# A change to a kernel

A Trainium2 kernel in Tile. Each change is traced through the code before it is run; then its result is given, and at the end why.

## The inputs

From the reference program:

~~~python
D_MODEL = 1024
BATCH = 1
SEQ = 1024
DEPTH = 1
PLE_DIM = 256
RMS_EPS = 1e-6
DN_HEADS = 4
DN_HEAD_DIM = 128
DN_WIDTH = DN_HEADS * DN_HEAD_DIM
DN_CONV = 4
DN_CHUNK = 64
SWA_Q_HEADS = 8
SWA_KV_HEADS = 2
SWA_HEAD_DIM = 64
SWA_WIDTH = SWA_Q_HEADS * SWA_HEAD_DIM
SWA_KV_WIDTH = SWA_KV_HEADS * SWA_HEAD_DIM
WINDOW = 128
ROPE_THETA = 500000.0
ROT_DIM = SWA_HEAD_DIM // 4
MIX_WIDTH = DN_WIDTH + SWA_WIDTH
IN_COLS = 3 * DN_WIDTH + DN_WIDTH + 2 * DN_HEADS + SWA_WIDTH + 2 * SWA_KV_WIDTH
PEER_HEADS = 8
PEER_N_KEYS = 128
PEER_EXPERTS = PEER_N_KEYS * PEER_N_KEYS
PEER_TOPK = 16
PEER_KEY_DIM = 128
PEER_QUERY_DIM = 2 * PEER_KEY_DIM
PEER_BLOCK = 128
kernel_name = "hybrid_deltanet_swa_peer_block"
_first_inputs = setup_inputs
_narrow_inputs = setup_inputs
~~~

The reference program's inputs, by name, type and shape:

~~~text
x: float32 [1, 1024, 1024]
p: float32 [1, 1, 1024, 256]
positions: int32 [1, 1024]
mix_norm: float32 [1, 1024]
w_in: float32 [1, 1024, 2824]
conv_w: float32 [1, 4, 1536]
dn_dt_bias: float32 [1, 4]
dn_a_log: float32 [1, 4]
dn_out_norm: float32 [1, 128]
attn_sinks: float32 [1, 8]
w_out: float32 [1, 1024, 1024]
ffn_norm: float32 [1, 1024]
peer_wq: float32 [1, 1024, 2048]
peer_keys: float32 [1, 8, 2, 128, 128]
peer_u: float32 [1, 16384, 1024]
peer_v: float32 [1, 16384, 1024]
ple_norm: float32 [1, 1024]
ple_gate: float32 [1, 1024, 1024]
ple_proj: float32 [1, 256, 1024]
final_norm: float32 [1024]
~~~

## The kernel

This version passes the check below. Parts that the changes do not touch are left out, as marked.

~~~python
from contextlib import ExitStack
import concourse.bass as bass
import concourse.tile as tile
from concourse import mybir
from concourse._compat import with_exitstack
F32 = mybir.dt.float32
F32R = mybir.dt.float32r
BF = mybir.dt.bfloat16
I32 = mybir.dt.int32
U32 = mybir.dt.uint32
AF = mybir.ActivationFunctionType
ALU = mybir.AluOpType
# ... lines 13 to 15 left out
P = 128
T = 1024
NBLK = 8
D = 1024
DK = 8
# ... lines 21 to 23 left out
GROUPS = [[0, 1], [2, 3], [4, 5], [6, 7]]
ABLK = [5, 6, 7]
BBLK = [0, 1, 2, 3, 4]
NA = len(ABLK)
GC = 4
# ... lines 29 to 31 left out
def _consts():
    import numpy as np
    r = np.arange(P)
    parts = [np.eye(P), r[:, None] <= r[None, :], r[:, None] > r[None, :], np.ones((P, P)),
             np.broadcast_to(r[None, :], (P, P)), r[None, :] > r[:, None]]
    for l in range(7):
# ... lines 38 to 40 left out
        parts.append(low if l == 0 else low.T[:, r % (2 * s) >= s])
# ... lines 42 to 50 left out
def block_kernel(ctx: ExitStack, tc, I, out, dbg=None):
    nc = tc.nc
    V, S, G, PE = nc.vector, nc.scalar, nc.gpsimd, nc.tensor
    NB = NBLK - NA
    NT = NB * P
    def copy(o, i, **k):
        return S.activation(o, i, AF.Copy, **k)
    def tt(o, a, b, op):
        return V.tensor_tensor(o, a, b, op)
    def stt(o, a, s, b, op0, op1, **k):
        return V.scalar_tensor_tensor(o, a, s, b, op0, op1, **k)
    def bc(ap, axis, n):
        u = ap.unsqueeze(axis)
        shape = list(u.shape)
        shape[axis] = n
        return u.to_broadcast(shape)
    cp = ctx.enter_context(tc.tile_pool(name="cp", bufs=1))
# ... lines 68 to 74 stand in the diff
    def bank(tag, shape=None):
        pool, n = banks[tag]
        t = pool.tile([P, 512], F32, tag=tag, name="bk_" + tag, bufs=n)
        if shape is None:
            return t
        n = 1
        for s in shape:
            n *= s
        v = t[:, :n]
        if len(shape) == 2:
            v = v.rearrange("p (a b) -> p a b", a=shape[0])
        return v
    cst = cp.tile([P, I["consts"].shape[1]], F32, name="cst")
    nc.sync.dma_start(cst, I["consts"])
    C = {n: cst[:, i * P:(i + 1) * P] for i, n in enumerate(CONSTS)}
    LV = cst[:, len(CONSTS) * P:len(CONSTS) * P + 384].rearrange("p (l k) -> p l k", l=6)
    sel = cst[:, len(CONSTS) * P + 384:]
    sel_b = cp.tile([P, 48], BF, name="sel_b")
    nc.vector.tensor_copy(sel_b, sel[:, 58:106])
    ident, UI, SL, ones, iota = (C[n] for n in ("ident", "ui", "sl", "ones", "iota"))
    def mm(o, l, r, start=True, stop=True):
        PE.matmul(o, l, r, start=start, stop=stop)
    def tr(o, i):
        PE.transpose(o, i, ident)
    def mm3(o, lh, ll, rh, rl, first, last):
        mm(o, lh, rh, first, False)
        mm(o, lh, rl, False, False)
        mm(o, ll, rh, False, last)
    x1d = dr.tile([NBLK, P, D], F32, name="x1d")
    h2d = dr.tile([max(NA, 1), P, D], F32, name="h2d")
    h2Td = [dr.tile([P, DK, NT], F32, name=f"h2Td{i}") for i in range(2)]
# ... lines 106 to 108 left out
    def rsqrt(pool, dst, src, scale, n):
# ... lines 110 to 112 left out
        V.tensor_scalar(v, src, scale, EPS, op0=ALU.mult, op1=ALU.add)
        V.tensor_scalar(i, v.bitcast(I32), 1, None, op0=ALU.logical_shift_right)
        V.tensor_scalar(i, i, -1.0, 1597463007.0, op0=ALU.mult, op1=ALU.add)
        y = i.bitcast(F32)
        for it in range(3):
            tt(t, y, y, ALU.mult)
            stt(t, t, -0.5, v, ALU.mult, ALU.mult)
            stt(dst if it == 2 else y, t, 1.5, y, ALU.add, ALU.mult)
    def transpose_split(tag, src, hi, lo, cols):
        for j in range(2):
            pt = bank(tag, [4, P])
            for i in range(4):
                tr(pt[:, i, :], src[:, (4 * j + i) * P:(4 * j + i + 1) * P])
            copy(hi[:, 4 * j:4 * j + 4, cols], pt)
            tt(lo[:, 4 * j:4 * j + 4, cols], pt, hi[:, 4 * j:4 * j + 4, cols], ALU.subtract)
    def split(raw, hi, lo):
        copy(hi, raw)
        tt(lo, raw, hi, ALU.subtract)
    qkvn = dr.tile([NBLK, P, 12, P], F32, name="qkvn")
    zcn = dr.tile([NBLK, P, 1280], F32, name="zcn")
    gall = cp.tile([P, NBLK, 4], F32, name="gall")
    ball = cp.tile([P, NBLK, 4], F32, name="ball")
    egall = cp.tile([P, 3, NBLK, 4], F32, name="egall")
    cos = cp.tile([P, NBLK, 8], F32, name="cos")
    sin = cp.tile([P, NBLK, 8], F32, name="sin")
    woc = [dr.tile([8, P, 4, 256], F32, name=f"woc{i}") for i in range(2)]
    wqc = [dr.tile([16, P, DK, P], F32, name=f"wqc{i}") for i in range(2)]
    wgc = [dr.tile([DK, P, D], F32, name=f"wgc{i}") for i in range(2)]
    prd = dr.tile([NBLK, P, D], F32, name="prd")
    def row(pool, key, n):
        t = pool.tile([P, n], F32, name=key)
        nc.sync.dma_start(t, I[key].partition_broadcast(P))
        return t
    def norm(pool, tag, xt, w, bufs):
        h = pool.tile([P, D], F32, tag=tag, name="h", bufs=bufs)
        ss = pool.tile([P, 1], F32, tag=tag + "ss", name="ss")
        S.activation(h, xt, AF.Square, accum_out=ss)
        rs = pool.tile([P, 1], F32, tag=tag + "rs", name="rs")
# ... lines 151 to 202 stand in the diff
                        for k in range(2):
                            ts_ = slice(b * P, (b + 1) * P)
# ... lines 205 to 382 stand in the diff
        nc.sync.dma_start(pi, I["pos"])
        pf = pool.tile([P, NBLK], F32, name="pos_f", bufs=1)
        V.tensor_copy(pf, pi)
        f = lambda nm: pool.tile([P, NBLK, 8], F32, tag=nm, name=nm, bufs=1)
        r, k, kl, t = f("rp_r"), f("rp_k"), f("rp_kl"), f("rp_t")
        kh = pool.tile([P, NBLK, 8], F32R, name="rp_kh", bufs=1)
        ki = pool.tile([P, NBLK, 8], I32, name="rp_ki", bufs=1)
        tt(r, bc(pf, 2, 8), bc(sel[:, 0:8], 1, NBLK), ALU.mult)
        import math
# ... lines 392 to 396 left out
        for i in range(5):
# ... lines 398 to 406 left out
            parts.append(float(q))
# ... lines 408 to 413 left out
        for c in parts:
            stt(r, kh.bitcast(F32), -c, r, ALU.mult, ALU.add)
            stt(r, kl, -c, r, ALU.mult, ALU.add)
        V.tensor_scalar(k, r, 1.0 / two_pi, 12582912.0, op0=ALU.mult, op1=ALU.add)
        V.tensor_scalar(k, k, -12582912.0, None, op0=ALU.add)
        for c in parts[:4]:
            stt(r, k, -c, r, ALU.mult, ALU.add)
        lim = 3.1415925
        V.tensor_scalar(t, r, lim, -lim, op0=ALU.min, op1=ALU.max)
        S.activation(sin, t, AF.Sin)
        V.tensor_scalar(r, r, math.pi / 2, None, op0=ALU.add)
        V.tensor_scalar(k, r, math.pi, None, op0=ALU.is_gt)
        for c in parts[:3]:
# ... lines 427 to 433 stand in the diff
        nc.sync.dma_start(qkv, qkv_d)
        zs = t4("zs")
        nc.sync.dma_start(zs.rearrange("p a b -> p (a b)"), zc_d[:, 0:512])
        sq = dn.tile([P, 8], F32, tag="sq", name="sq", bufs=2)
        junk = dn.tile([P, P], F32, tag="junk", name="junk", bufs=1)
        for i in range(8):
            S.activation(junk, qkv[:, i], AF.Square, accum_out=sq[:, i:i + 1])
        rq = dn.tile([P, 8], F32, tag="rq", name="rq", bufs=2)
        rsqrt(dn, rq, sq, 0.25, 8)
# ... lines 443 to 445 left out
        tt(cf[:, 0], rq[:, 0:4], eg[:, 0], ALU.mult)
        tt(cf[:, 1], rq[:, 4:8], eg[:, 1], ALU.mult)
        tt(cf[:, 2], rq[:, 4:8], eg[:, 0], ALU.mult)
        tt(cf[:, 2], cf[:, 2], beta, ALU.mult)
        V.tensor_scalar(cf[:, 3], beta, 0.5, None, op0=ALU.mult)
        def scaled(tag, base, col, bufs=1):
            t = t4(tag, bufs)
            for h in range(4):
                copy(t[:, h], qkv[:, base + h], scale=col[:, h:h + 1])
            return t
        def transposed(src, tag, bufs=1):
            p_ = bank("dn", [4, P])
            for h in range(4):
                tr(p_[:, h], src[:, h])
            t = t4(tag, bufs)
            copy(t, p_)
# ... lines 462 to 465 left out
        qT = transposed(qn, "qT")
# ... lines 467 to 502 left out
        for l in range(1, 7):
# ... lines 504 to 510 left out
            pq = bank("dn", [4, 64])
# ... lines 512 to 520 left out
            if l < 6:
                px = bank("dn", [4, P])
                for h in range(4):
                    tr(px[:, h], Y[:, h])
                X = t4("X")
                copy(X, px)
        pw = bank("dn", [4, P])
        for h in range(4):
            mm(pw[:, h], kb[:, h], Y[:, h])
        nw = t4("qT")
        copy(nw, pw, scale=-1.0)
        S0, S1 = dn_state[b % 2], dn_state[(b + 1) % 2]
        pv = bank("dn", [4, P])
        for h in range(4):
            mm(pv[:, h], Y[:, h], vb[:, h], True, False)
            mm(pv[:, h], nw[:, h], S0[:, h], False, True)
        vn = t4("nat", 2)
        copy(vn, pv)
        pS = bank("dn", [4, P])
        for h in range(4):
            mm(pS[:, h], kd[:, h], vn[:, h])
        for h in range(4):
            stt(S1[:, h], S0[:, h], eg[:, 2, h:h + 1], pS[:, h], ALU.mult, ALU.add)
        po = bank("dn", [4, P])
        for h in range(4):
            mm(po[:, h], qgT[:, h], S0[:, h], True, False)
            mm(po[:, h], aq[:, h], vn[:, h], False, True)
        so = dn.tile([P, 4], F32, tag="so", name="so", bufs=2)
        for h in range(4):
            S.activation(junk, po[:, h], AF.Square, accum_out=so[:, h:h + 1])
        ro = dn.tile([P, 4], F32, tag="ro", name="ro", bufs=2)
        rsqrt(dn, ro, so, 1.0 / P, 4)
        for h in range(4):
            stt(zs[:, h], po[:, h], ro[:, h:h + 1], zs[:, h], ALU.mult, ALU.mult)
        pt = bank("dn", [4, P])
        for h in range(4):
# ... lines 557 to 563 stand in the diff
        cb, sb = bc(cos[:, b], 1, 10), bc(sin[:, b], 1, 10)
        r = dn.tile([P, 4, 10, 8], F32, tag="rope", name="rope")
        tt(r[:, 0], x1, cb, ALU.mult)
        tt(r[:, 1], x2, sb, ALU.mult)
        tt(r[:, 2], x2, cb, ALU.mult)
        tt(r[:, 3], x1, sb, ALU.mult)
        tt(x1, r[:, 0], r[:, 1], ALU.subtract)
        tt(x2, r[:, 2], r[:, 3], ALU.add)
        pt = bank("sw", [4, P])
        for j in range(4):
            tr(pt[:, j], qk[:, 2 * j:2 * j + 2].rearrange("p a b -> p (a b)"))
        qT = dn.tile([P, 4, P], F32, tag="sqT", name="sqT")
        copy(qT, pt)
        pk = bank("sw", [P])
        tr(pk, qk[:, 8:10].rearrange("p a b -> p (a b)"))
        kz = dn.tile([P, 2, P], F32, tag="kz", name="kz", bufs=3)
        vz = dn.tile([P, 2, P], F32, tag="vz", name="vz", bufs=3)
        G.memset(kz, 0.0)
        G.memset(vz, 0.0)
        copy(kz[0:64, 0], pk[0:64])
        copy(kz[64:128, 1], pk[64:128])
        for kv in range(2):
            G.tensor_copy(vz[:, kv, 64 * kv:64 * kv + 64], qk[:, 10 + kv])
        prev = state.get("kv")
        s = dn.tile([P, 8, P], F32, tag="s", name="s")
        for j in range(4):
            p_ = bank("sw")
            pv = p_.rearrange("p (w k t) -> p w k t", w=2, k=2)
            for kv in range(2):
                mm(pv[:, 0, kv], qT[:, j], kz[:, kv])
                if prev is not None:
                    mm(pv[:, 1, kv], qT[:, j], prev[0][:, kv])
# ... lines 596 to 605 left out
        es = dn.tile([P, 8], F32, tag="es", name="es", bufs=2)
# ... lines 607 to 634 left out
    def first_topk(tk, sc, v, iu):
        V.max(out=v[:, 0:8], in_=sc)
        V.max_index(out=iu[:, 0:8], in_max=v[:, 0:8], in_values=sc)
        r = tk.tile([P, P], F32, tag="tkr", name="tkr", bufs=2)
        V.match_replace(out=r, in_to_replace=v[:, 0:8], in_values=sc, imm_value=NEG)
        V.max(out=v[:, 8:16], in_=r)
        V.max_index(out=iu[:, 8:16], in_max=v[:, 8:16], in_values=r)
    def topk(sm, tk, bg, b, v, iu):
# ... lines 643 to 668 left out
        for hh in range(2):
# ... lines 670 to 673 left out
            def summed(dst, x):
                tt(x[:, :, 0:8], x[:, :, 0:8], x[:, :, 8:16], ALU.add)
                tt(x[:, :, 0:4], x[:, :, 0:4], x[:, :, 4:8], ALU.add)
                tt(x[:, :, 0:2], x[:, :, 0:2], x[:, :, 2:4], ALU.add)
                tt(dst, x[:, :, 0], x[:, :, 1], ALU.add)
            def by_head(x):
                return x.rearrange("p (h k) a -> p h k a", h=4)
            tt(ge, bc(ps_, 2, 16), bc(sel_b[:, 0:16], 1, 64), ALU.is_ge)
            tt(by_head(t3), by_head(ge), bc(dx[:, 4 * hh:4 * hh + 4], 2, 16), ALU.mult)
            summed(i1[:, ks], t3)
            tt(t3, ge, bc(sel_b[:, 16:32], 1, 64), ALU.mult)
            st = tk.tile([P, 64], BF, tag="st", name="st")
            summed(st, t3)
            tt(st, ps_, st, ALU.subtract)
            tt(ge, bc(st, 2, 16), bc(sel_b[:, 32:48], 1, 64), ALU.is_equal)
            tt(by_head(t3), by_head(ge), bc(ix[:, 4 * hh:4 * hh + 4, 1], 2, 16), ALU.mult)
            summed(i2[:, ks], t3)
        ga = gate_a[:, ABLK.index(b)] if b in ABLK else tk.tile([P, P], F32, tag="ga", name="ga")
        gv = ga.rearrange("p (h k) -> p h k", k=16)
        tt(gv, bs, bs[:, :, 0:1].to_broadcast([P, 8, 16]), ALU.subtract)
        S.activation(gv, gv, AF.Exp)
        gs = tk.tile([P, 8], F32, tag="gs", name="gs")
        V.tensor_reduce(gs, gv, AX, ALU.add)
        V.reciprocal(gs, gs)
        tt(gv, gv, bc(gs, 2, 16), ALU.mult)
        if b in ABLK:
            stt(eidx[:, ABLK.index(b)], i1, 128.0, i2, ALU.mult, ALU.add)
            return
        pt = bank("gm", [4, P])
        tr(pt[:, 0], i1)
        tr(pt[:, 1], i2)
        tr(pt[:, 2], ga)
        tT = tk.tile([P, 3, P], F32, tag="tT", name="tT")
        copy(tT, pt[:, 0:3])
        NTK = 4
        for tb in range(P // TB):
# ... lines 710 to 717 stand in the diff
                    copy(o2[:, i], o2[:, i], scale=tT[:, 2, c0 + i:c0 + i + 1])
                for q in range(NTK // 4):
                    pg = bank("gm", [4, P])
                    for i in range(4):
                        mm(pg[:, i], o2[:, 4 * q + i], o1[:, 4 * q + i])
                    t0 = t8 * NTK + 4 * q
                    copy(stage[:, :, t0:t0 + 4].rearrange("p e t -> p t e"), pg)
            G.dma_start(gd[(b - BBLK[0]) * (P // TB) + tb], stage)
    def gather_block(gp, a):
        b = ABLK[a]
        h2n = gp.tile([P, D], F32, tag="hacc", name="h2n", bufs=1)
        nc.sync.dma_start(h2n, h2d[a])
        dots = gp.tile([P, P], F32, tag="dots", name="dots", bufs=1)
        def rows(tab, s):
            r = gp.tile([P, D], F32, tag="rows", name="rows")
            G.indirect_dma_start(out=r, out_offset=None, in_=tab,
                                 in_offset=bass.IndirectOffsetOnAxis(ap=eidx[:, a, s:s + 1], axis=0))
            return r
        for s in range(P):
            u = rows(I["u"], s)
            V.tensor_tensor_reduce(out=u, in0=u, in1=h2n, op0=ALU.mult, op1=ALU.add, scale=1.0, scalar=0.0,
# ... lines 739 to 741 left out
        S.activation(w, dots, AF.Gelu_apprx_tanh)
        tt(w, w, gate_a[:, a], ALU.mult)
        acc = gp.tile([P, D], F32, tag="hacc", name="acc", bufs=1)
        nc.sync.dma_start(acc, x1d[b])
        for s in range(P):
            v = rows(I["v"], s)
            stt(acc, v, w[:, s:s + 1], acc, ALU.mult, ALU.add)
            yield
        nc.sync.dma_start(x1d[b], acc)
# ... lines 751 to 753 left out
    def dense(xB):
        with ExitStack() as es:
            pp = es.enter_context(tc.tile_pool(name="pp", bufs=1, reuse_waits="tile"))
            up = es.enter_context(tc.tile_pool(name="up", bufs=2, reuse_waits="tile"))
            gp = es.enter_context(tc.tile_pool(name="gp", bufs=GBUF, side="right"))
            vp = es.enter_context(tc.tile_pool(name="vp", bufs=2, side="right", reuse_waits="tile"))
# ... lines 760 to 770 left out
            for cg in range(NE // GC):
# ... lines 772 to 775 left out
                for ci in range(GC):
# ... lines 777 to 788 left out
                    wh = vp.tile([P, NT], F32R, tag="wh", name="wh", bufs=GC + 1)
                    wl = vp.tile([P, NT], F32R, tag="wl", name="wl", bufs=GC + 1)
# ... lines 791 to 805 left out
                for bi in range(NB):
                    for j in range(2):
                        cs = slice(j * 512, (j + 1) * 512)
                        py = bank("y")
                        for ci in range(GC):
                            (vh, vl), (wh, wl) = vs[ci], ws[ci]
                            ts_ = slice(bi * P, (bi + 1) * P)
# ... lines 813 to 816 left out
    def final(xB):
        with ExitStack() as es:
            cf = es.enter_context(tc.tile_pool(name="fc", bufs=1, reuse_waits="tile"))
            wg = [cf.tile([P, DK, D], F32R, name=f"wg{i}") for i in range(2)]
            fp = es.enter_context(tc.tile_pool(name="fp", bufs=2, reuse_waits="tile"))
            psum(es, g=4, tp=4)
            for i in range(2):
                for k in range(DK):
                    nc.sync.dma_start(wg[i][:, k].bitcast(F32), wgc[i][k])
            plew = row(cf, "ple_norm", D)
            finw = row(cf, "final_norm", D)
            order = ABLK + BBLK
            def pre(b):
                if b in ABLK:
                    xt = fp.tile([P, D], F32, tag="xt", name="xt", bufs=3)
                    nc.sync.dma_start(xt, x1d[b])
                else:
                    xt = xB[:, b - BBLK[0]]
                pr = fp.tile([P, D], F32, tag="pr", name="pr", bufs=3)
                nc.sync.dma_start(pr, prd[b])
                h = norm(fp, "h", xt, plew, 2)
                hh = fp.tile([P, DK, P], F32R, tag="hh", name="hh")
                hl = fp.tile([P, DK, P], F32R, tag="hl", name="hl")
                transpose_split("tp", h, hh, hl, slice(0, P))
                return b, xt, pr, hh, hl
            def post(b, xt, pr, hh, hl):
                for j in range(2):
                    cs = slice(j * 512, (j + 1) * 512)
                    pg = bank("g")
                    for dk in range(DK):
                        mm3(pg, hh[:, dk], hl[:, dk], wg[0][:, dk, cs], wg[1][:, dk, cs],
                            dk == 0, dk == DK - 1)
                    gt = fp.tile([P, 512], F32, tag="gt", name="gt")
                    S.activation(gt, pg, AF.Tanh, scale=0.5)
                    stt(gt, gt, 1.0, pr[:, cs], ALU.add, ALU.mult)
                    tt(xt[:, cs], gt, xt[:, cs], ALU.add)
                o = norm(fp, "o", xt, finw, 2)
                nc.sync.dma_start(out[b * P:(b + 1) * P, :], o)
            nxt = pre(order[0])
# ... lines 856 to 863 stand in the diff
        final(xB)
def _host(inputs):
    import numpy as np
    c = np.ascontiguousarray
    a = {k: np.asarray(v) for k, v in inputs.items()}
    w = a["w_in"][0]
    wq4 = w[:, 2056:2568].reshape(1024, 2, 4, 64).transpose(0, 2, 1, 3).reshape(1024, 512)
    rest = np.concatenate([w[:, 1536:2048], wq4, w[:, 2568:2696], w[:, 2696:2824], w[:, 2048:2056]], axis=1)
    wo = a["w_out"][0]
    wo_s = wo[512:].reshape(2, 4, 64, 1024).transpose(1, 0, 2, 3).reshape(512, 1024)
    d = {
        "consts": _consts(),
        "x": a["x"][0],
        "pos": a["positions"][0].reshape(8, 128).T,
        "mix_norm": a["mix_norm"][0],
        "wc": w[:, :1536].reshape(8, 128, 12, 128).transpose(2, 1, 0, 3),
        "wr": rest.reshape(8, 128, 1288),
        "convw": a["conv_w"][0].reshape(4, 12, 128).transpose(2, 1, 0),
        "dt_bias": a["dn_dt_bias"][0],
        "a_log": a["dn_a_log"][0],
        "out_norm": a["dn_out_norm"][0],
        "sinks": a["attn_sinks"][0].reshape(2, 4).T.reshape(8),
        "wo": np.concatenate([wo[:512], wo_s], axis=0).reshape(8, 128, 1024),
        "ffn_norm": a["ffn_norm"][0],
        "wq": a["peer_wq"][0].reshape(8, 128, 16, 128).transpose(2, 1, 0, 3),
        "keysT": a["peer_keys"][0].reshape(16, 128, 128).transpose(2, 0, 1),
# ... lines 890 to 893 left out
        "wg": a["ple_gate"][0].reshape(8, 128, 1024),
        "wp": a["ple_proj"][0].reshape(2, 128, 1024),
# ... lines 896 to 914 left out
~~~

## The check

Each version is built for the chip and then run in the instruction-level simulator with its race detector on. The run must end, and the outputs must be finite and agree with the reference within bounds. A version can fail by a data race, a semaphore race, a deadlock, NaN or inf, wrong values, a read of memory that it has not written, or a refusal by the build. The simulator fills memory that was never written with NaN and refuses most reads of bytes that still belong to an earlier tile. Tile gives a tile its slot at its first write; tiles of one tag take their slots in the order in which the code first writes them, while other ready work may be reordered; a deadlock over slots is found when the kernel is built. The race detector takes semaphore waits and drains, with what follows from them, as order. Queue order serves between TensorE's matmuls and transposes, except in the row-tile case below; on another engine it does not order a compute instruction's write after an earlier compute instruction's read, whatever the distance. It also counts as data races, when nothing orders them, two engines on one PSUM bank and 32-partition quadrant, reads included; two matmuls from different row tiles of one tiling mode into one bank and quadrant; and two Pool instructions in which different Q7 cores both read or both write the same 16 partitions, the cores being counted from each operand's start partition. A wait on an engine's compute instruction covers its earlier compute instructions. Most reads of SBUF or PSUM bytes last written under another tensor's name are refused, padding included.

## Change 1, to the kernel above

~~~diff
--- before.py
+++ after.py
@@ -68,7 +68,6 @@
     dr = ctx.enter_context(tc.tile_pool(name="dr", bufs=1, space=DRAM))
     banks = {}
     def psum(es, **tags):
-        banks.clear()
         pool = es.enter_context(tc.tile_pool(name="ps" + "".join(tags), bufs=1, space=PSUM, reuse_waits="tile"))
         for t, n in tags.items():
             banks[t] = (pool, n)
@@ -151,52 +150,47 @@
         rsqrt(pool, rs, ss, 1.0 / D, 1)
         stt(h, xt, rs, w, ALU.mult, ALU.mult)
         return h
-    def project():
-        with ExitStack() as es:
-            c1 = es.enter_context(tc.tile_pool(name="c1", bufs=1))
-            wp = es.enter_context(tc.tile_pool(name="wp", bufs=4))
-            sm = es.enter_context(tc.tile_pool(name="sm", bufs=2))
-            psum(es, acc=4, tp=4)
-            def weights(src, shape):
-                hi = wp.tile(shape, F32R, tag="whi", name="whi")
-                lo = wp.tile(shape, F32R, tag="wlo", name="wlo")
-                raw = wp.tile(shape, F32, tag="wraw", name="wraw")
-                nc.sync.dma_start(raw, src)
-                split(raw, hi, lo)
-                return hi, lo
-            mixw = row(c1, "mix_norm", D)
-            hTh = c1.tile([P, DK, T], F32R, name="hTh")
-            hTl = c1.tile([P, DK, T], F32R, name="hTl")
-            for b in range(NBLK):
-                xt = sm.tile([P, D], F32, tag="xt", name="xt", bufs=3)
-                nc.sync.dma_start(xt, I["x"][b * P:(b + 1) * P, :])
-                transpose_split("tp", norm(sm, "h", xt, mixw, 2), hTh, hTl, slice(b * P, (b + 1) * P))
-            convw = c1.tile([P, 12, 4], F32, name="convw")
-            nc.sync.dma_start(convw, I["convw"])
-            onorm = row(c1, "out_norm", P)
-            V.tensor_scalar(onorm, onorm, 0.5, None, op0=ALU.mult)
-            dtb = row(c1, "dt_bias", 4)
-            nea = row(c1, "a_log", 4)
-            S.activation(nea, nea, AF.Exp)
-            V.tensor_scalar(nea, nea, -1.0, None, op0=ALU.mult)
-            def cached(src, shape, dst):
-                hi, lo = weights(src, shape)
-                G.dma_start(dst[0], hi.bitcast(F32))
-                G.dma_start(dst[1], lo.bitcast(F32))
-            def cached_tile(i):
-                if i < 8:
-                    ti, dh = i // 2, i % 2
-                    cached(I["wo"][4 * dh:4 * dh + 4, :, ti * 256:(ti + 1) * 256].rearrange("k p c -> p k c"),
-                           [P, 4, 256], [w[i] for w in woc])
-                elif i < 24:
-                    cached(I["wq"][i - 8], [P, DK, P], [w[i - 8] for w in wqc])
-                else:
-                    cached(I["wg"][i - 24], [P, D], [w[i - 24] for w in wgc])
-            def projected():
-                wps = [weights(I["wp"][k], [P, D]) for k in range(2)]
-                pts = [weights(I["pT"][k], [P, T]) for k in range(2)]
-                for b in range(NBLK):
-                    pr = sm.tile([P, D], F32, tag="craw", name="pr")
+    halo = []
+    H = T // 2
+    HB = NBLK // 2
+    def project(hf, es):
+        t0 = hf * H
+        b0 = hf * HB
+        c1, wp, sm = es
+        mixw, convw, onorm, dtb, nea = halo[0]
+        prevs = halo[1]
+        def weights(src, shape):
+            hi = wp.tile(shape, F32R, tag="whi", name="whi")
+            lo = wp.tile(shape, F32R, tag="wlo", name="wlo")
+            raw = wp.tile(shape, F32, tag="wraw", name="wraw")
+            nc.sync.dma_start(raw, src)
+            split(raw, hi, lo)
+            return hi, lo
+        hTh = c1.tile([P, DK, H], F32R, tag="hTh", name="hTh")
+        hTl = c1.tile([P, DK, H], F32R, tag="hTl", name="hTl")
+        for b in range(HB):
+            xt = sm.tile([P, D], F32, tag="xt", name="xt", bufs=2)
+            nc.sync.dma_start(xt, I["x"][t0 + b * P:t0 + (b + 1) * P, :])
+            transpose_split("tp", norm(sm, "h", xt, mixw, 2), hTh, hTl, slice(b * P, (b + 1) * P))
+        def cached(src, shape, dst):
+            hi, lo = weights(src, shape)
+            G.dma_start(dst[0], hi.bitcast(F32))
+            G.dma_start(dst[1], lo.bitcast(F32))
+        def cached_tile(i):
+            if i < 8:
+                ti, dh = i // 2, i % 2
+                cached(I["wo"][4 * dh:4 * dh + 4, :, ti * 256:(ti + 1) * 256].rearrange("k p c -> p k c"),
+                       [P, 4, 256], [w[i] for w in woc])
+            elif i < 24:
+                cached(I["wq"][i - 8], [P, DK, P], [w[i - 8] for w in wqc])
+            else:
+                cached(I["wg"][i - 24], [P, D], [w[i - 24] for w in wgc])
+        def projected():
+            wps = [weights(I["wp"][k], [P, D]) for k in range(2)]
+            for hb in range(2):
+                pts = [weights(I["pT"][k, :, hb * H:(hb + 1) * H], [P, H]) for k in range(2)]
+                for b in range(HB):
+                    pr = sm.tile([P, D], F32, tag="xt", name="pr")
                     for j in range(2):
                         pp_ = bank("acc")
                         cs = slice(j * 512, (j + 1) * 512)
@@ -205,178 +199,205 @@
                             mm3(pp_, pts[k][0][:, ts_], pts[k][1][:, ts_], wps[k][0][:, cs], wps[k][1][:, cs],
                                 k == 0, k == 1)
                         copy(pr[:, cs], pp_, scale=0.5)
-                    G.dma_start(prd[b], pr)
-            for ct in range(12):
-                wh, wl = weights(I["wc"][ct], [P, DK, P])
-                if ct >= 1:
-                    for i in range((ct - 1) * 32 // 11, ct * 32 // 11):
-                        cached_tile(i)
-                raw = sm.tile([P, 3 + T], F32, tag="craw", name="craw")
+                    G.dma_start(prd[hb * HB + b], pr)
+        for ct in range(12):
+            wh, wl = weights(I["wc"][ct], [P, DK, P])
+            if hf:
+                for i in range(ct * 32 // 12, (ct + 1) * 32 // 12):
+                    cached_tile(i)
+            raw = sm.tile([P, 3 + H], F32, tag="craw", name="craw")
+            if hf:
+                V.tensor_copy(raw[:, :3], prevs[:, ct])
+            else:
                 V.memset(raw[:, :3], 0.0)
-                for n in range(2):
-                    pc = bank("acc")
-                    cs = slice(n * 512, (n + 1) * 512)
-                    for dk in range(DK):
-                        mm3(pc, wh[:, dk], wl[:, dk], hTh[:, dk, cs], hTl[:, dk, cs], dk == 0, dk == DK - 1)
-                    copy(raw[:, 3 + n * 512:3 + (n + 1) * 512], pc)
-                acc = sm.tile([P, T], F32, tag="cacc", name="cacc")
-                copy(acc, raw[:, 3:], scale=convw[:, ct, 3:4])
-                for j in (2, 1, 0):
-                    stt(acc, raw[:, j:j + T], convw[:, ct, j:j + 1], acc, ALU.mult, ALU.add)
-                th = raw[:, 3:]
-                S.activation(th, acc, AF.Tanh, scale=0.5)
-                stt(acc, th, 1.0, acc, ALU.add, ALU.mult)
-                qs = sm.tile([P, NBLK, P], F32, tag="cst", name="cst")
-                for n in range(2):
-                    pt = bank("tp", [4, P])
-                    for i in range(4):
-                        b = 4 * n + i
-                        tr(pt[:, i, :], acc[:, b * P:(b + 1) * P])
-                    copy(qs[:, 4 * n:4 * n + 4], pt)
-                G.dma_start(qkvn[:, :, ct, :].rearrange("b p c -> p b c"), qs)
-            ba = c1.tile([P, NBLK, 8], F32, name="ba")
-            for ti in range(5):
-                w = 264 if ti == 4 else 256
-                c0 = ti * 256
-                whs = [weights(I["wr"][4 * dh:4 * dh + 4, :, c0:c0 + w].rearrange("k p c -> p k c"), [P, 4, w])
-                       for dh in range(2)]
-                for b in range(NBLK):
-                    pc = bank("acc", [w])
-                    bs_ = slice(b * P, (b + 1) * P)
+            pc = bank("acc")
+            for dk in range(DK):
+                mm3(pc, wh[:, dk], wl[:, dk], hTh[:, dk], hTl[:, dk], dk == 0, dk == DK - 1)
+            copy(raw[:, 3:], pc)
+            if not hf:
+                V.tensor_copy(prevs[:, ct], raw[:, H:H + 3])
+            acc = sm.tile([P, H], F32, tag="cacc", name="cacc")
+            copy(acc, raw[:, 3:], scale=convw[:, ct, 3:4])
+            for j in (2, 1, 0):
+                stt(acc, raw[:, j:j + H], convw[:, ct, j:j + 1], acc, ALU.mult, ALU.add)
+            th = raw[:, 3:]
+            S.activation(th, acc, AF.Tanh, scale=0.5)
+            stt(acc, th, 1.0, acc, ALU.add, ALU.mult)
+            qs = sm.tile([P, HB, P], F32, tag="cst", name="cst")
+            pt = bank("tp", [HB, P])
+            for i in range(HB):
+                tr(pt[:, i, :], acc[:, i * P:(i + 1) * P])
+            copy(qs, pt)
+            G.dma_start(qkvn[b0:b0 + HB, :, ct, :].rearrange("b p c -> p b c"), qs)
+        ba = c1.tile([P, HB, 8], F32, tag="ba", name="ba")
+        for ti in range(5):
+            w = 264 if ti == 4 else 256
+            c0 = ti * 256
+            whs = [weights(I["wr"][4 * dh:4 * dh + 4, :, c0:c0 + w].rearrange("k p c -> p k c"), [P, 4, w])
+                   for dh in range(2)]
+            for b in range(HB):
+                pc = bank("acc", [w])
+                bs_ = slice(b * P, (b + 1) * P)
+                for dk in range(DK):
+                    wh, wl = whs[dk // 4]
+                    mm3(pc, hTh[:, dk, bs_], hTl[:, dk, bs_], wh[:, dk % 4], wl[:, dk % 4],
+                        dk == 0, dk == DK - 1)
+                zt = sm.tile([P, 256], F32, tag="zt", name="zt", bufs=4)
+                if ti < 2:
+                    S.activation(zt, pc, AF.Tanh, scale=0.5)
+                    stt(zt, zt, 1.0, pc, ALU.add, ALU.mult)
+                    zv = zt.rearrange("p (a b) -> p a b", b=P)
+                    tt(zv, zv, bc(onorm, 1, 2), ALU.mult)
+                else:
+                    copy(zt, pc[:, :256])
+                if ti == 4:
+                    copy(ba[:, b, :], pc[:, 256:264])
+                G.dma_start(zcn[b0 + b, :, c0:c0 + 256], zt)
+        ball_, gall_ = ball[:, b0:b0 + HB], gall[:, b0:b0 + HB]
+        S.activation(ball_, ba[:, :, 0:4], AF.Exp, scale=-1.0)
+        V.tensor_scalar(ball_, ball_, 1.0, None, op0=ALU.add)
+        V.reciprocal(ball_, ball_)
+        av = c1.tile([P, HB, 4], F32, tag="av", name="av")
+        tt(av, ba[:, :, 4:8], bc(dtb, 1, HB), ALU.add)
+        stt(gall_, av, -1.0, av, ALU.mult, ALU.max)
+        S.activation(gall_, gall_, AF.Exp, scale=-1.0)
+        V.tensor_scalar(gall_, gall_, 1.0, None, op0=ALU.add)
+        S.activation(gall_, gall_, AF.Ln)
+        stt(gall_, av, 0.0, gall_, ALU.max, ALU.add)
+        tt(gall_, gall_, bc(nea, 1, HB), ALU.mult)
+        pe = bank("acc", [3, HB * 4])
+        gf = gall_.rearrange("p a b -> p (a b)")
+        mm(pe[:, 0], UI, gf)
+        mm(pe[:, 1], SL, gf)
+        mm(pe[:, 2], ones, gf)
+        S.activation(egall[:, :, b0:b0 + HB].rearrange("p a b c -> p a (b c)"), pe, AF.Exp)
+        if hf:
+            projected()
+    def upstream():
+        with ExitStack() as em:
+            c2 = em.enter_context(tc.tile_pool(name="c2", bufs=1, reuse_waits="tile"))
+            dn = em.enter_context(tc.tile_pool(name="dn", bufs=1, reuse_waits="tile"))
+            psum(em, dn=2, sw=2)
+            with ExitStack() as es:
+                c1 = es.enter_context(tc.tile_pool(name="c1", bufs=1, side="right"))
+                wp = es.enter_context(tc.tile_pool(name="wp", bufs=3, side="right"))
+                sm = es.enter_context(tc.tile_pool(name="sm", bufs=2, side="right"))
+                psum(es, acc=2, tp=2)
+                mixw = row(c1, "mix_norm", D)
+                convw = c1.tile([P, 12, 4], F32, name="convw")
+                nc.sync.dma_start(convw, I["convw"])
+                onorm = row(c1, "out_norm", P)
+                V.tensor_scalar(onorm, onorm, 0.5, None, op0=ALU.mult)
+                dtb = row(c1, "dt_bias", 4)
+                nea = row(c1, "a_log", 4)
+                S.activation(nea, nea, AF.Exp)
+                V.tensor_scalar(nea, nea, -1.0, None, op0=ALU.mult)
+                prevs = c1.tile([P, 12, 3], F32, name="prevs")
+                halo[:] = [(mixw, convw, onorm, dtb, nea), prevs]
+                rope_tables(sm, cos, sin)
+                project(0, (c1, wp, sm))
+                mixers = mixing(c2, dn)
+                mixers(0)
+                project(1, (c1, wp, sm))
+            with ExitStack() as es:
+                retrieve = retrieving(c2, es)
+                for gi in range(len(GROUPS)):
+                    if gi + 1 < len(GROUPS):
+                        mixers(gi + 1)
+                    retrieve(gi)
+    mts = {}
+    def mixing(c2, dn):
+        sink = row(c2, "sinks", 8)
+        state = {}
+        dn_state = [c2.tile([P, 4, P], F32, name=f"dnS{i}") for i in range(2)]
+        V.memset(dn_state[0], 0.0)
+        def mixers(gi):
+            grp = GROUPS[gi]
+            t = c2.tile([P, 2, DK, len(grp) * P], F32R, tag="mT", name="mT")
+            mTh, mTl = mts[gi] = t[:, 0], t[:, 1]
+            for bi, b in enumerate(grp):
+                cols = slice(bi * P, (bi + 1) * P)
+                deltanet(dn, dn_state, b, qkvn[b], zcn[b], gall[:, b], ball[:, b], egall[:, :, b], mTh, mTl, cols)
+                swa(dn, state, b, zcn[b], cos, sin, sink, mTh, mTl, cols)
+        return mixers
+    def retrieving(c2, es):
+        wp = es.enter_context(tc.tile_pool(name="wp2", bufs=4, side="right", reuse_waits="tile"))
+        hp = es.enter_context(tc.tile_pool(name="hp", bufs=1, side="right", reuse_waits="tile"))
+        sm = es.enter_context(tc.tile_pool(name="sm2", bufs=2, side="right", reuse_waits="tile"))
+        tk = es.enter_context(tc.tile_pool(name="tk", bufs=1, side="right", reuse_waits="tile"))
+        bg = es.enter_context(tc.tile_pool(name="bg", bufs=1, side="right", reuse_waits="tile"))
+        psum(es, s3=2, gm=2)
+        ffnw = row(hp, "ffn_norm", D)
+        def weights(src, shape):
+            hi = wp.tile(shape, F32R, tag="whi", name="whi")
+            lo = wp.tile(shape, F32R, tag="wlo", name="wlo")
+            nc.sync.dma_start(hi.bitcast(F32), src[0])
+            nc.sync.dma_start(lo.bitcast(F32), src[1])
+            return hi, lo
+        def retrieve(gi):
+            grp = GROUPS[gi]
+            nb = len(grp)
+            N = nb * P
+            mTh, mTl = mts[gi]
+            xts = []
+            for bi, b in enumerate(grp):
+                xt = sm.tile([P, D], F32, tag="xt", name="x1")
+                nc.sync.dma_start(xt, I["x"][b * P:(b + 1) * P, :])
+                xts.append(xt)
+            for ti in range(4):
+                cs = slice(ti * 256, (ti + 1) * 256)
+                pcs = [bank("s3", [256]) for _ in range(nb)]
+                for dh in range(4):
+                    wh, wl = weights([w[ti * 2 + dh // 2][:, 2 * (dh % 2):2 * (dh % 2) + 2] for w in woc],
+                                     [P, 2, 256])
+                    for bi in range(nb):
+                        bs_ = slice(bi * P, (bi + 1) * P)
+                        for k in range(2):
+                            dk = 2 * dh + k
+                            mm3(pcs[bi], mTh[:, dk, bs_], mTl[:, dk, bs_], wh[:, k], wl[:, k],
+                                dk == 0, dk == DK - 1)
+                for bi in range(nb):
+                    tt(xts[bi][:, cs], pcs[bi], xts[bi][:, cs], ALU.add)
+            h2 = hp.tile([P, 2, DK, N], F32R, tag="h2", name="h2")
+            h2h, h2l = h2[:, 0], h2[:, 1]
+            for bi, b in enumerate(grp):
+                xt = xts[bi]
+                bs_ = slice(bi * P, (bi + 1) * P)
+                G.dma_start(x1d[b], xt)
+                h = norm(sm, "h", xt, ffnw, 1)
+                if b in ABLK:
+                    G.dma_start(h2d[ABLK.index(b)], h)
+                transpose_split("s3", h, h2h, h2l, bs_)
+                if b in BBLK:
+                    t0 = (b - BBLK[0]) * P
+                    G.dma_start(h2Td[0][:, :, t0:t0 + P], h2h.bitcast(F32)[:, :, bs_])
+                    G.dma_start(h2Td[1][:, :, t0:t0 + P], h2l.bitcast(F32)[:, :, bs_])
+            tv = [sm.tile([P, 16, 16], F32, tag="tv", name="tv") for _ in grp]
+            tiu = [sm.tile([P, 16, 16], U32, tag="tiu", name="tiu") for _ in grp]
+            for q4 in range(4):
+                qT = []
+                keysT = sm.tile([P, 4, P], F32, tag="keysT", name="keysT", bufs=1)
+                nc.sync.dma_start(keysT, I["keysT"][:, 4 * q4:4 * q4 + 4])
+                for q in range(4 * q4, 4 * q4 + 4):
+                    whs = [weights([w[q][:, 4 * dh:4 * dh + 4] for w in wqc], [P, 4, P]) for dh in range(2)]
+                    pq = bank("s3", [N])
                     for dk in range(DK):
                         wh, wl = whs[dk // 4]
-                        mm3(pc, hTh[:, dk, bs_], hTl[:, dk, bs_], wh[:, dk % 4], wl[:, dk % 4],
-                            dk == 0, dk == DK - 1)
-                    zt = sm.tile([P, 256], F32, tag="zt", name="zt", bufs=4)
-                    if ti < 2:
-                        S.activation(zt, pc, AF.Tanh, scale=0.5)
-                        stt(zt, zt, 1.0, pc, ALU.add, ALU.mult)
-                        zv = zt.rearrange("p (a b) -> p a b", b=P)
-                        tt(zv, zv, bc(onorm, 1, 2), ALU.mult)
-                    else:
-                        copy(zt, pc[:, :256])
-                    if ti == 4:
-                        copy(ba[:, b, :], pc[:, 256:264])
-                    G.dma_start(zcn[b, :, c0:c0 + 256], zt)
-            S.activation(ball, ba[:, :, 0:4], AF.Exp, scale=-1.0)
-            V.tensor_scalar(ball, ball, 1.0, None, op0=ALU.add)
-            V.reciprocal(ball, ball)
-            av = c1.tile([P, NBLK, 4], F32, name="av")
-            tt(av, ba[:, :, 4:8], bc(dtb, 1, NBLK), ALU.add)
-            stt(gall, av, -1.0, av, ALU.mult, ALU.max)
-            S.activation(gall, gall, AF.Exp, scale=-1.0)
-            V.tensor_scalar(gall, gall, 1.0, None, op0=ALU.add)
-            S.activation(gall, gall, AF.Ln)
-            stt(gall, av, 0.0, gall, ALU.max, ALU.add)
-            tt(gall, gall, bc(nea, 1, NBLK), ALU.mult)
-            pe = bank("acc", [3, NBLK * 4])
-            gf = gall.rearrange("p a b -> p (a b)")
-            mm(pe[:, 0], UI, gf)
-            mm(pe[:, 1], SL, gf)
-            mm(pe[:, 2], ones, gf)
-            S.activation(egall.rearrange("p a b c -> p a (b c)"), pe, AF.Exp)
-            rope_tables(sm, cos, sin)
-            projected()
-    def mix():
-        with ExitStack() as es:
-            c2 = es.enter_context(tc.tile_pool(name="c2", bufs=1, reuse_waits="tile"))
-            wp = es.enter_context(tc.tile_pool(name="wp2", bufs=4, side="right", reuse_waits="tile"))
-            sm = es.enter_context(tc.tile_pool(name="sm2", bufs=2, side="right", reuse_waits="tile"))
-            hp = es.enter_context(tc.tile_pool(name="hp", bufs=1, side="right", reuse_waits="tile"))
-            tk = es.enter_context(tc.tile_pool(name="tk", bufs=1, side="right", reuse_waits="tile"))
-            dn = es.enter_context(tc.tile_pool(name="dn", bufs=1, reuse_waits="tile"))
-            bg = es.enter_context(tc.tile_pool(name="bg", bufs=1, reuse_waits="tile"))
-            psum(es, dn=2, sw=2, s3=2, gm=2)
-            ffnw = row(c2, "ffn_norm", D)
-            sink = row(c2, "sinks", 8)
-            state = {}
-            dn_state = [c2.tile([P, 4, P], F32, name=f"dnS{i}") for i in range(2)]
-            V.memset(dn_state[0], 0.0)
-            def weights(src, shape):
-                hi = wp.tile(shape, F32R, tag="whi", name="whi")
-                lo = wp.tile(shape, F32R, tag="wlo", name="wlo")
-                nc.sync.dma_start(hi.bitcast(F32), src[0])
-                nc.sync.dma_start(lo.bitcast(F32), src[1])
-                return hi, lo
-            def pair(name, n):
-                t = (hp if name == "h2" else bg).tile([P, 2, DK, n], F32R, tag=name, name=name)
-                return t[:, 0], t[:, 1]
-            mts = {}
-            def mixers(gi):
-                grp = GROUPS[gi]
-                mTh, mTl = mts[gi] = pair("mT", len(grp) * P)
-                for bi, b in enumerate(grp):
-                    cols = slice(bi * P, (bi + 1) * P)
-                    deltanet(sm, dn, dn_state, b, qkvn[b], zcn[b], gall[:, b], ball[:, b],
-                             egall[:, :, b], mTh, mTl, cols)
-                    swa(sm, dn, state, b, zcn[b], cos, sin, sink, mTh, mTl, cols)
-            def retrieve(gi):
-                grp = GROUPS[gi]
-                nb = len(grp)
-                N = nb * P
-                mTh, mTl = mts[gi]
-                xts = []
-                for bi, b in enumerate(grp):
-                    xt = sm.tile([P, D], F32, tag="xt", name="x1")
-                    nc.sync.dma_start(xt, I["x"][b * P:(b + 1) * P, :])
-                    xts.append(xt)
-                for ti in range(4):
-                    cs = slice(ti * 256, (ti + 1) * 256)
-                    pcs = [bank("s3", [256]) for _ in range(nb)]
-                    for dh in range(4):
-                        wh, wl = weights([w[ti * 2 + dh // 2][:, 2 * (dh % 2):2 * (dh % 2) + 2] for w in woc],
-                                         [P, 2, 256])
-                        for bi in range(nb):
-                            bs_ = slice(bi * P, (bi + 1) * P)
-                            for k in range(2):
-                                dk = 2 * dh + k
-                                mm3(pcs[bi], mTh[:, dk, bs_], mTl[:, dk, bs_], wh[:, k], wl[:, k],
-                                    dk == 0, dk == DK - 1)
-                    for bi in range(nb):
-                        tt(xts[bi][:, cs], pcs[bi], xts[bi][:, cs], ALU.add)
-                h2h, h2l = pair("h2", N)
-                for bi, b in enumerate(grp):
-                    xt = xts[bi]
-                    bs_ = slice(bi * P, (bi + 1) * P)
-                    G.dma_start(x1d[b], xt)
-                    h = norm(sm, "h", xt, ffnw, 1)
-                    if b in ABLK:
-                        G.dma_start(h2d[ABLK.index(b)], h)
-                    transpose_split("s3", h, h2h, h2l, bs_)
-                    if b in BBLK:
-                        t0 = (b - BBLK[0]) * P
-                        G.dma_start(h2Td[0][:, :, t0:t0 + P], h2h.bitcast(F32)[:, :, bs_])
-                        G.dma_start(h2Td[1][:, :, t0:t0 + P], h2l.bitcast(F32)[:, :, bs_])
-                tv = [sm.tile([P, 16, 16], F32, tag="tv", name="tv") for _ in grp]
-                tiu = [sm.tile([P, 16, 16], U32, tag="tiu", name="tiu") for _ in grp]
-                for q4 in range(4):
-                    qT = []
-                    keysT = sm.tile([P, 4, P], F32, tag="keysT", name="keysT", bufs=1)
-                    nc.sync.dma_start(keysT, I["keysT"][:, 4 * q4:4 * q4 + 4])
-                    for q in range(4 * q4, 4 * q4 + 4):
-                        whs = [weights([w[q][:, 4 * dh:4 * dh + 4] for w in wqc], [P, 4, P]) for dh in range(2)]
-                        pq = bank("s3", [N])
-                        for dk in range(DK):
-                            wh, wl = whs[dk // 4]
-                            mm3(pq, wh[:, dk % 4], wl[:, dk % 4], h2h[:, dk], h2l[:, dk], dk == 0, dk == DK - 1)
-                        qt = sm.tile([P, N], F32, tag="qt", name="qt", bufs=5)
-                        copy(qt, pq)
-                        qT.append(qt)
-                    for bi in range(nb):
-                        pk = bank("s3", [4, P])
-                        for i in range(4):
-                            mm(pk[:, i], qT[i][:, bi * P:(bi + 1) * P], keysT[:, i])
-                        sc = sm.tile([P, 4, P], F32, tag="sc", name="sc", bufs=2)
-                        copy(sc, pk)
-                        for i in range(4):
-                            first_topk(tk, sc[:, i], tv[bi][:, 4 * q4 + i], tiu[bi][:, 4 * q4 + i])
-                for bi, b in enumerate(grp):
-                    topk(sm, tk, bg, b, tv[bi], tiu[bi])
-            mixers(0)
-            for gi in range(len(GROUPS)):
-                if gi + 1 < len(GROUPS):
-                    mixers(gi + 1)
-                retrieve(gi)
+                        mm3(pq, wh[:, dk % 4], wl[:, dk % 4], h2h[:, dk], h2l[:, dk], dk == 0, dk == DK - 1)
+                    qt = sm.tile([P, N], F32, tag="qt", name="qt", bufs=5)
+                    copy(qt, pq)
+                    qT.append(qt)
+                for bi in range(nb):
+                    pk = bank("s3", [4, P])
+                    for i in range(4):
+                        mm(pk[:, i], qT[i][:, bi * P:(bi + 1) * P], keysT[:, i])
+                    sc = sm.tile([P, 4, P], F32, tag="sc", name="sc", bufs=2)
+                    copy(sc, pk)
+                    for i in range(4):
+                        first_topk(tk, sc[:, i], tv[bi][:, 4 * q4 + i], tiu[bi][:, 4 * q4 + i])
+            for bi, b in enumerate(grp):
+                topk(sm, tk, bg, b, tv[bi], tiu[bi])
+        return retrieve
     def rope_tables(pool, cos, sin):
         n = NBLK * 8
         pi = pool.tile([P, NBLK], I32, name="pos_i", bufs=1)
@@ -427,7 +448,7 @@
             stt(r, k, -c, r, ALU.mult, ALU.add)
         V.tensor_scalar(t, r, lim, -lim, op0=ALU.min, op1=ALU.max)
         S.activation(cos, t, AF.Sin)
-    def deltanet(sm, dn, dn_state, b, qkv_d, zc_d, g, beta, eg, mTh, mTl, cols):
+    def deltanet(dn, dn_state, b, qkv_d, zc_d, g, beta, eg, mTh, mTl, cols):
         def t4(tag, bufs=1):
             return dn.tile([P, 4, P], F32, tag=tag, name=tag, bufs=bufs)
         qkv = dn.tile([P, 12, P], F32, tag="qkv", name="qkv")
@@ -557,7 +578,7 @@
             tr(pt[:, h], zs[:, h])
         copy(mTh[:, 0:4, cols], pt)
         tt(mTl[:, 0:4, cols], pt, mTh[:, 0:4, cols], ALU.subtract)
-    def swa(sm, dn, state, b, zc_d, cos, sin, sink, mTh, mTl, cols):
+    def swa(dn, state, b, zc_d, cos, sin, sink, mTh, mTl, cols):
         qk = dn.tile([P, 12, 64], F32, tag="qk", name="qk", bufs=1)
         nc.sync.dma_start(qk.rearrange("p a b -> p (a b)"), zc_d[:, 512:1280])
         x1, x2 = qk[:, 0:10, 0:8], qk[:, 0:10, 8:16]
@@ -710,8 +731,8 @@
             stage = bg.tile([P, NE, TB], F32, tag="stage", name="stage")
             for t8 in range(TB // NTK):
                 c0 = tb * TB + t8 * NTK
-                o1 = tk.tile([P, NTK, P], F32, tag="o1", name="o1", bufs=2)
-                o2 = tk.tile([P, NTK, P], F32, tag="o2", name="o2", bufs=2)
+                o1 = bg.tile([P, NTK, P], F32, tag="o1", name="o1", bufs=2)
+                o2 = bg.tile([P, NTK, P], F32, tag="o2", name="o2", bufs=2)
                 tt(o1, bc(iota, 1, NTK), bc(tT[:, 0, c0:c0 + NTK], 2, P), ALU.is_equal)
                 tt(o2, bc(iota, 1, NTK), bc(tT[:, 1, c0:c0 + NTK], 2, P), ALU.is_equal)
                 for i in range(NTK):
@@ -856,8 +877,7 @@
             for i in range(NBLK):
                 cur, nxt = nxt, pre(order[i + 1]) if i + 1 < NBLK else None
                 post(*cur)
-    project()
-    mix()
+    upstream()
     with tc.tile_pool(name="xB", bufs=1, reuse_waits="tile") as xp:
         xB = xp.tile([P, NB, D], F32, name="xB")
         dense(xB)
~~~

### Trace

Step 1, inventory in diff order.
- `banks.clear()` is removed, so tags of several open PSUM pools coexist.
- `project` becomes a half-sequence routine over H = 512 tokens and HB = 4 blocks. Its pools are passed in, its constants come from `halo`, and `hTh`/`hTl` are [P, 8, 512]. `xt` has 2 buffers, `pr` moves from tag `craw` to tag `xt`, and `pts` is loaded per half.
- The convolution takes three columns from `prevs`. All cached tiles are written in half 1. `ba` and `av` shrink to HB blocks, and `ball_`, `gall_` and `egall` are sliced by `b0`.
- `upstream` opens c2, dn, psum(dn=2, sw=2), then c1, wp (bufs=3, formerly 4), sm, psum(acc=2, tp=2). It runs project(0), mixers(0), project(1), then the retrieval pools with psum(s3=2, gm=2).
- `mT` moves from bg to c2, and `ffnw` moves to hp.
- `deltanet` and `swa` lose their `sm` argument. `o1` and `o2` move from tk to bg.
- `project(); mix()` becomes `upstream()`.

Step 2, PSUM. With dn 2, sw 2, acc 2 and tp 2, each tile is one [P, 512] F32 bank of 2 KiB. The sum is 8 of 8 banks. After the inner stack closes, s3 2 and gm 2 take the place of acc and tp, again 8. Could a stale dictionary entry be picked up? `final` overwrites `tp` through `psum(es, g=4, tp=4)`, and inside `retrieve` the tags are only s3 and gm, both freshly set. Nothing printed picks a closed pool.

Step 3, the convolution halo. In half 0, `raw` has 515 columns and `raw[:, 3 + t]` holds token t. `V.tensor_copy(prevs[:, ct], raw[:, H:H + 3])` reads columns 512 to 514, which are tokens 509, 510 and 511. Half 1 puts them in columns 0 to 2, where `raw[:, j:j + H]` wants them. Does the tanh destroy them first? `th = raw[:, 3:]` is written later in the code, and Tile orders that write after the read. `prevs` has all 12 entries written in half 0 before half 1 reads any. The values are right.

Step 4, slices of the gates. `gall_` for b0 = 4 is [P, 4, 4] with strides 4 and 1, so `(a b)` merges to 16 contiguous columns. `pe` is [3, 16], and the `egall` slice [P, 3, 4, 4] has strides 32, 4, 1 and merges to [P, 3, 16]. The shapes agree. mixers(0) reads blocks 0 and 1, which project(0) wrote. Blocks 2 and 3 also come from half 0, while blocks 4 to 7 come from half 1, traced before mixers(2).

Step 5, `wp` in the ordinary loops. In the ct loop each trip holds one whi/wlo pair, and a cached tile holds one until its two `G.dma_start` reads end. For ct = 0, 6 and 11 in half 1 the cached indices are 0-1, 16-18 and 29-31. None needs more than one live pair of its own. In the `wr` loop, `whs` holds two pairs through four blocks. Two live pairs fit in 3 slots, and the third slot prefetches the next one.

Step 6, `wp` in `projected()`, run by project(1). Its lines are `wps = [weights(I["wp"][k], [P, D]) for k in range(2)]`, then inside `for hb in range(2)`: `pts = [weights(I["pT"][k, :, hb * H:(hb + 1) * H], [P, H]) for k in range(2)]`. All go through `hi = wp.tile(shape, F32R, tag="whi", name="whi")`, and the size does not matter, since tiles of one tag share its slots. How many are live at the first product?
- wps[0].hi takes a slot once earlier tiles are released.
- wps[1].hi takes the second.
- pts[0].hi takes the third.
- pts[1].hi needs a fourth slot, but `tile_pool(name="wp", bufs=3, side="right")` gives three.

Can one of the three be released before pts[1].hi is written? The readers are `mm3(pp_, pts[k][0][:, ts_], pts[k][1][:, ts_], wps[k][0][:, cs], wps[k][1][:, cs],` over b = 0..3 and j = 0, 1, for both halves.
- pts[0].hi is read at k = 0 of all 8 (b, j) products of hb = 0. The bank tag `acc` has 2 slots. Product (0, 0) at k = 0 and product (0, 1) at k = 0 could run, but product (1, 0) needs an `acc` bank. That bank is freed by `copy(pr[:, cs], pp_, scale=0.5)`, which reads the sum after the k = 1 term, and that term reads pts[1]. So pts[0].hi is not released.
- wps[0].hi and wps[1].hi are read again at hb = 1 by products that need the second pair of `pts`. Their tiles come after pts[1].hi in the tag's order. So neither is released.

The write `copy(hi, raw)` for pts[1] therefore waits for a release that waits for that same write. `wlo` has the identical cycle. Reordering does not help, because every candidate release lies behind a k = 1 matmul. With bufs=4 the earlier code held exactly these four tiles.

Step 7, the other circular candidate, `mT` with one buffer. mixers(gi + 1) writes the next `mT` before retrieve(gi) is traced, so that write waits for the last `mTh`/`mTl` reads of retrieve(gi). Those reads need wp2, s3 and sm2 slots, and no printed line of `mixers` takes any of these. So retrieve(gi) can go ahead and the wait ends. The `kv` state spans groups within dn at 3 buffers, and each block reads only the previous block's pair.

Step 8, the rest. The `xt` tag serves xt and pr, both [P, 1024] with 2 slots, each consumed at once by norm or DMA. `o1` and `o2` in bg keep 2 slots. Whether left-out lines of `deltanet` or `swa` name `sm` is not visible. The SBUF total cannot be formed, as many dn tiles are left out. c1 and wp shrink noticeably, which makes room for dn and c2 beside them.

Step 9, weighing. The halo, slices and banks hold. The slot shortage in `projected()` holds on every schedule: four simultaneously needed `whi` tiles against three slots. It should be met when the kernel is built, before any value is computed. A space refusal is possible but unsupported by a formed sum. The forecast is a slot deadlock in `wp`.

Verdict before the run: it deadlocks (chance of passing: 3 in 100).

### Result

The version deadlocked.

~~~text
DeadlockException: Deadlock detected!
Tile vz_8227 (needed by I-8229, InstMemset from kernel.py::603) is waiting for a slot of tag 'vz' (without tag= or offset=, a tile's tag is its name) of pool 'dn' (bufs=3); all of that tag's slots are held by vz_4622, vz_5053, vz_7796.
Tile mT_4271 (needed by I-4701, InstActivation from kernel.py::57) is waiting for a slot of tag 'mT' (without tag= or offset=, a tile's tag is its name) of pool 'c2' (bufs=1); all of that tag's slots are held by mT_1571.
Tile kz_10969 (needed by I-10971, InstMemset from kernel.py::602) is waiting for a slot of tag 'kz' (without tag= or offset=, a tile's tag is its name) of pool 'dn' (bufs=3); all of that tag's slots are held by kz_5052, kz_7795, kz_8226.
Tile qk_8208 (needed by I-8209, InstDMACopy from kernel.py::583) is waiting for a slot of tag 'qk' (without tag= or offset=, a tile's tag is its name) of pool 'dn' (bufs=1); all of that tag's slots are held by qk_7777.
Tile whi_4085 (needed by I-4089, InstActivation from kernel.py::57) is waiting for a slot of tag 'whi' (without tag= or offset=, a tile's tag is its name) of pool 'wp' (bufs=3); all of that tag's slots are held by whi_4067, whi_4073, whi_4079.
Tile bk_acc_4110 (needed by I-4111, InstMatmult from kernel.py::95) is waiting for a slot of tag 'acc' of pool 'psacctp' (bufs=2); all of that tag's slots are held by bk_acc_4092, bk_acc_4100.
Tile whi_5208 (needed by I-5210, InstDMACopy from kernel.py::334) is waiting for a slot of tag 'whi' (without tag= or offset=, a tile's tag is its name) of pool 'wp2' (bufs=4); all of that tag's slots are held by whi_5140, whi_5156, whi_5172, whi_5188.
Tile wlo_5209 (needed by I-5211, InstDMACopy from kernel.py::335) is waiting for a slot of tag 'wlo' (without tag= or offset=, a tile's tag is its name) of pool 'wp2' (bufs=4); all of that tag's slots are held by wlo_5141, wlo_5157, wlo_5173, wlo_5189.
[cut]
~~~

## Trying a fix

Step 6 found this fault: whi_4085 is the high part of pts[1], and whi_4067, whi_4073 and whi_4079 are wps[0], wps[1] and pts[0]. Packing both k of a half into one [P, 2, H] tile lowers the need from four slots to the three of wp.

~~~diff
--- before.py
+++ after.py
@@ -189,5 +189,5 @@
             wps = [weights(I["wp"][k], [P, D]) for k in range(2)]
             for hb in range(2):
-                pts = [weights(I["pT"][k, :, hb * H:(hb + 1) * H], [P, H]) for k in range(2)]
+                pts = weights(I["pT"][:, :, hb * H:(hb + 1) * H].rearrange("k p t -> p k t"), [P, 2, H])
                 for b in range(HB):
                     pr = sm.tile([P, D], F32, tag="xt", name="pr")
@@ -197,5 +197,5 @@
                         for k in range(2):
                             ts_ = slice(b * P, (b + 1) * P)
-                            mm3(pp_, pts[k][0][:, ts_], pts[k][1][:, ts_], wps[k][0][:, cs], wps[k][1][:, cs],
+                            mm3(pp_, pts[0][:, k, ts_], pts[1][:, k, ts_], wps[k][0][:, cs], wps[k][1][:, cs],
                                 k == 0, k == 1)
                         copy(pr[:, cs], pp_, scale=0.5)
~~~

Three whi and three wlo tiles now serve the products, and the second half's pair waits only for products of the first. The packed tile holds 1024 elements, below the 1056 of the widest wr tile, so no slot grows. The mT, kz, vz and qk waits should end once project(1) finishes, since retrieve(0) can then read mT. A space refusal or a race hidden so far remains possible, but nothing printed points to one. Chance of passing: 80 in 100.

The patched version passed the check.

The run confirms that packing the two `k` slices ends the deadlock and that the version then agrees with the reference; the patched version was not run on a chip. The patch cures the fault for the check. A `k = 0` term now waits for the packed load and split of both slices. `bufs=4` on `wp` would supply the fourth slot, but whether it fits in space the printed lines do not settle.

## Why change 1 failed

Tiles of one tag share its `bufs` slots and take them in the order of their first writes, whatever their shapes. The rule comes from the check's text and the code. Before the change `bufs=4` on `wp` protected these lines, one slot for each of the four tiles. The `mT`, `kz`, `vz`, `qk` and `wp2` waits were downstream: they ended with the repair, which leaves their lines alone.

On a chip. The build stops while the instructions are being ordered, so no program exists and nothing reaches a chip.

The trace in hindsight. The forecast of a slot deadlock in `wp` was right, and step 6 decided it. Step 5 is false in a count: it gives ct = 6 the cached indices "16-18", but `6 * 32 // 12` is 16 and `7 * 32 // 12` is 18, exclusive, so they are 16 and 17. That does not touch the finding. Step 7 closed the `mT` cycle in isolation; an `mT` wait does appear in the message, held up behind the stall, and the patched version leaves `mT` alone and passes, which settles that doubt. Step 8 left open the SBUF total and any use of `sm` in left-out lines; the patched version passed, so neither was a fault.

To carry over. When a change lowers a pool's `bufs` or adds tiles that are held together, count for each tag the tiles that must be live before the first of them can be released, including lists built by a comprehension and held across an outer loop, and check whether the PSUM slots let enough products start for any of them to be released.
